# Transformer layer: two gated FFNs around a differential-attention and retention mixer

A Trainium2 kernel in Tile, and a series of changes to it. Each change is traced through the code, then its result is given.

Weights arrive by `nc.sync` DMA, mostly in `raw` and `raw2` tiles, and are split into an F32R high part by ScalarE and a low part by VectorE. Products add high-high, high-low and low-high matmuls in PSUM, in `pm` tiles of two banks or `ps` tiles of one. The mixer projects queries, keys, values and gates in `IN_ORDER` for two halves of the 576 columns, while `pump` slips attention and retention steps in between the matmuls. Many activations live in the sixteen `b` slots, many temporaries in the seven `n2` slots. Tile places all semaphores, and the slot counts of each tag bound how far the work can run ahead.

## The inputs

The reference program's inputs, by name, type and shape:

~~~text
x_prompt: float32 [1, 512, 1024]
x_sample: float32 [1, 64, 1024]
state_ret: float32 [1, 1, 4, 128, 128]
cache_diff_k: float32 [1, 1, 512, 4, 2, 64]
cache_diff_v: float32 [1, 1, 512, 4, 128]
ffn1_pre_g: float32 [1, 1024]
ffn1_w_gate: float32 [1, 1024, 2816]
ffn1_w_up: float32 [1, 1024, 2816]
ffn1_w_down: float32 [1, 2816, 1024]
ffn1_post_g: float32 [1, 1024]
mix_pre_g: float32 [1, 1024]
w_in: float32 [1, 1024, 3584]
ret_norm_g: float32 [1, 4, 128]
diff_lq1: float32 [1, 64]
diff_lk1: float32 [1, 64]
diff_lq2: float32 [1, 64]
diff_lk2: float32 [1, 64]
diff_norm_g: float32 [1, 128]
w_out: float32 [1, 1024, 1024]
mix_post_g: float32 [1, 1024]
ffn2_pre_g: float32 [1, 1024]
ffn2_w_gate: float32 [1, 1024, 2816]
ffn2_w_up: float32 [1, 1024, 2816]
ffn2_w_down: float32 [1, 2816, 1024]
ffn2_post_g: float32 [1, 1024]
~~~

## The kernel

This version passes the check below. Parts that the changes do not touch are left out, as marked.

~~~python
import math
from contextlib import ExitStack
import numpy as np
import concourse.bacc as bacc
import concourse.bass as bass
import concourse.tile as tile
from concourse import mybir
from concourse.bass_utils import run_bass_kernel_spmd
F32 = mybir.dt.float32
F32R = mybir.dt.float32r
AF = mybir.ActivationFunctionType
ALU = mybir.AluOpType
AX = mybir.AxisListType
P = 128
D = 1024
KT = D // P
TP, TS = 512, 64
T = TP + TS
HOFF = (0, 256)
HN = (256, 320)
DFF = 2816
MT = DFF // P
GROUPS = (4, 6, 6, 6)
PLAIN = 4
RENORM_STEPS = 3
HT = T // 2
BIG, IN_FFN = 16, 4
EPS = 1e-6
LAM_INIT = 0.8 - 0.6 * math.exp(-0.3 * 0)
DK = 128
RSCALE = DK ** -0.5
MASKED = -1e30
W_AHEAD = 6
W_BUFS = 12
RK = 2
RAW_BUFS, RAW2_BUFS = 3, 5
FIRST, LAST_FFN, LAST_MIX = 3, 4, 3
PUMP = 18
B_NOW = {2: 2, 4: 0}
QK_BUFS = 5
WARM = 11
V_PS = (("vd", 0),)
N2 = 7
def pair_shuffle(step, rows):
    return [(i ^ step) if i < rows else i for i in range(32)]
NB = (((0, 0, 128), (1, 128, 128)), ((2, 0, 128), (3, 128, 128), (4, 256, 64)))
class Weights:
    LOADS = {"P1": (0,), "P5": (0, 1, 2), "P6": (0, 1, 2), "P3": (0, 1, 2, 3)}
    def __init__(self, nc, raw_pool, w_pool):
        self.nc, self.raw, self.pool, self.raw2 = nc, raw_pool, w_pool, None
        self.parts, self.src, self.loaded, self.done = [], [], [], []
    def add(self, ap, nk, both=False):
        first = len(self.parts)
        for k in range(0, nk, RK):
            self.parts.append(("plain", len(self.src)))
            self.src.append((ap[:, k:k + RK, :], both and len(self.src) % 3 > 0))
        return list(range(first, len(self.parts)))
    def unit(self, ap):
        return {"ap": ap, "load": {}}
    def add_fast(self, unit, name):
        for b in self.LOADS.get(name, ()):
            if b not in unit["load"]:
                unit["load"][b] = len(self.src)
                self.src.append((unit["ap"][b], b in (1, 2)))
        self.parts.append((name, unit))
        return [len(self.parts) - 1]
    def load(self, raw=None):
        ap, second = self.src[len(self.loaded)]
        if raw is None:
            raw = self.raw2.tile([P, 512], F32, tag="raw2", name="raw2") if second else \
                self.raw.tile([P, 512], F32, tag="raw", name="raw")
        self.nc.sync.dma_start(out=raw.rearrange("p (k c) -> p k c", k=ap.shape[1]), in_=ap)
        self.loaded.append(raw)
    def ensure(self, upto, ahead=RAW_BUFS):
        while len(self.done) <= min(upto, len(self.parts) - 1):
            self.part(ahead)
    def part(self, ahead=RAW_BUFS):
        nc = self.nc
        kind, what = self.parts[len(self.done)]
        last = what if kind == "plain" else max(what["load"][b] for b in self.LOADS.get(kind, (0,)))
        while len(self.loaded) < min(last + ahead, len(self.src)) or len(self.loaded) <= last:
            self.load()
        then = None
        if kind == "plain":
            raw = self.loaded[what]
        else:
            block = {b: self.loaded[i] for b, i in what["load"].items() if i < len(self.loaded)}
            tt = nc.vector.tensor_tensor
            if kind == "P5":
                what["sum"] = self.raw2.tile([P, 512], F32, tag="raw2", name="wsum")
                tt(what["sum"], block[1], block[2], ALU.add)
            elif kind == "P6":
                tt(what["sum"], what["sum"], block[0], ALU.subtract)
                then = lambda: tt(block[1], block[0], block[1], ALU.subtract)
            elif kind == "P3":
                tt(what["sum"], block[3], what["sum"], ALU.subtract)
            raw = {"P1": block.get(0), "P7": block.get(1), "P4": block.get(2), "P2": block.get(3)}.get(kind)
            if raw is None:
                raw = what["sum"]
        hi = self.pool.tile([P, 512], F32R, tag="whi", name="whi")
        lo = self.pool.tile([P, 512], F32R, tag="wlo", name="wlo")
        nc.scalar.copy(hi, raw)
        nc.vector.tensor_tensor(lo, raw, hi.bitcast(F32), ALU.subtract)
        if then:
            then()
        self.done.append((hi, lo))
    def get(self, i):
        return [t.rearrange("p (k c) -> p k c", k=RK) for t in self.done[i]]
    def get_fast(self, i):
        return [t.rearrange("p (k c) -> p k c", k=4) for t in self.done[i]]
class Tagged:
    def __init__(self, pool, bufs):
        self.pool, self.bufs = pool, bufs
    def tile(self, shape, dtype, tag, name):
        return self.pool.tile(shape, dtype, tag=tag, name=name, bufs=self.bufs)
class Layer:
    IN_ORDER = [("vd", 0), ("qd", 0), ("kd", 0), ("qd", 1), ("kd", 1), ("vd", 1), ("kr", 0), ("qr", 0), ("vr", 0),
                ("kr", 1), ("qr", 1), ("vr", 1), ("gr", 0), ("gr", 1)]
    def __init__(self, nc, tc, ctx, io):
        self.nc, self.tc, self.io = nc, tc, io
        pool = lambda name, bufs=1, **k: ctx.enter_context(tc.tile_pool(name=name, bufs=bufs, **k))
        self.const = pool("const")
        self.bigs = pool("big", BIG)
        self.rp = pool("rp", 2)
        self.n2 = pool("n2", N2)
        self.w = Weights(nc, pool("raw", RAW_BUFS), pool("w", W_BUFS))
        self.pm = pool("pm", 2, space=bass.MemoryType.PSUM)
        self.ps = pool("ps", 4, space=bass.MemoryType.PSUM)
        self.spill = pool("spill", 1, space=bass.MemoryType.DRAM).tile([P, KT, T], F32, name="xspill")
        self.turn = 0
        self.bg, self.count = [], 0
        self.edges, self.r_pre, self.natural = [], [None, None], False
        self.rnat = [self.const.tile([P, 3], F32, name=f"rnat{i}") for i in range(2)]
    def big(self, name, dtype=F32):
        return self.bigs.tile([P, 2, T], dtype, tag="b", name=name)
    def cut(self, t, half):
        return t[:, :, HOFF[half]:HOFF[half] + HN[half]]
    def pair_tmp(self, half, name, n=None):
        t = self.n2.tile([P, 2, HN[1]], F32, tag="n2", name=name)
        return t[:, :, :n or HN[half]]
    def ps1(self, name):
        return self.ps.tile([P, 512], F32, tag="ps", name=name)
    def split(self, hi, lo, src):
        self.nc.scalar.copy(hi, src)
        self.nc.vector.tensor_tensor(lo, src, hi.bitcast(F32), ALU.subtract)
    def newton(self, out, v, y):
        nc = self.nc
        nc.vector.tensor_tensor(out, y, y, ALU.mult)
        nc.vector.scalar_tensor_tensor(out, v, -0.5, out, ALU.mult, ALU.mult)
        nc.vector.scalar_tensor_tensor(out, out, 1.5, y, ALU.add, ALU.mult)
    def rsqrt(self, out, ssq, scale, tmps):
        nc = self.nc
        v, y = tmps
        m = ssq.shape[0]
        nc.scalar.activation(y, ssq, AF.Abs_reciprocal_sqrt, bias=self.eps[:m], scale=scale)
        nc.vector.tensor_scalar(v, ssq, scale, EPS, ALU.mult, ALU.add)
        self.newton(out, v, y)
    def square(self, acc, half, t, name):
        nc = self.nc
        sq = self.pair_tmp(half, f"sq_{name}")
        nc.scalar.activation(sq, t, AF.Square)
        if acc is None:
            return sq
        nc.vector.tensor_tensor(acc, acc, sq, ALU.add)
        return acc
    def inv_rms(self, half, acc, name, natural=None):
        nc, n = self.nc, HN[half]
        ps = self.ps1(f"ssq_{name}")
        accs = acc
# ... lines 170 to 174 left out
        if natural is not None:
# ... lines 176 to 182 left out
            v = self.const.tile([P, cols], F32, name=f"natv{half}")
            y = self.const.tile([P, cols], F32, name=f"naty{half}")
            for c0, c1, m in ((0, 2, P), (2, 3, TS))[:1 + half]:
                self.rsqrt(out[:m, c0:c1], pn[:m, c0:c1], 1.0 / D, (v[:m, c0:c1], y[:m, c0:c1]))
        r = self.rp.tile([P, HN[1]], F32, tag=f"r{half}", name=f"r_{name}")[:, :n]
# ... lines 188 to 190 left out
    def gain_of(self, g, j, kk):
        return self.gain[:, g, 2 * j + kk:2 * j + kk + 1]
# ... lines 193 to 203 left out
    def set_x(self, tiles):
        self.X = tiles
        self.x = [[self.cut(t, half) for t in tiles] for half in range(2)]
    def reload_x(self, src):
        tiles = [self.big(f"x{j}") for j in range(4)]
        for j, t in enumerate(tiles):
            self.nc.gpsimd.dma_start(out=t, in_=src[:, 2 * j:2 * j + 2, :])
        self.set_x(tiles)
    def pre_rms(self, half, name, natural=None):
        acc = None
        for t in self.x[half]:
            acc = self.square(acc, half, t, name)
        return self.inv_rms(half, acc, name, natural)
    def late_rms(self, half):
        if self.r_pre[half] is None and self.first_hi:
            first, self.first_hi = self.first_hi, None
            with self.tc.issue_after(first.ins):
                self.late_rms(half)
        elif self.r_pre[half] is None:
            self.r_pre[half] = self.pre_rms(half, "pre", (self.rnat[half], NB[half]) if self.natural else None)
# ... lines 224 to 238 left out
    def boundary(self, half, y, acc, pre_g, after):
# ... lines 240 to 244 left out
        for j in range(4):
# ... lines 246 to 255 left out
            else:
                self.pre_pair(half, j, pre_g, h)
                if half == 1 and pre_g == 2:
                    if j % 2 == 0:
                        self.hs.append(self.n2.tile([P, 4, 2, TS], F32R, tag="n2", name="hs"))
# ... lines 261 to 276 left out
    def turn_y(self, y, yn, j, kks=(0, 1)):
        for kk in kks:
            for b in range(2):
                kt = 2 * j + kk
                self.nc.tensor.transpose(yn[b][:, kt // 4, kt % 4 * P:(kt % 4 + 1) * P],
                                         y[j][:, kk, b * P:(b + 1) * P], self.ident)
    def start_natural(self, y):
        self.yn = [self.pm.tile([P, 2, 512], F32, tag="pm", name="yn") for _ in range(2)]
        self.turn_y(y, self.yn, 0)
    def finish_natural(self, y, accs, x):
# ... lines 287 to 296 left out
        r, v, t = (self.const.tile([P, 2], F32, name=f"last{i}") for i in range(3))
# ... lines 298 to 312 left out
    def edge_steps(self, n):
        for _ in range(n):
            if self.edges:
                try:
                    next(self.edges[0])
                except StopIteration:
                    self.edges.pop(0)
    def pump(self, matmuls):
        self.count += matmuls
        while self.count >= PUMP:
            self.count -= PUMP
            self.step()
# ... lines 325 to 331 left out
    def drain(self):
        while self.bg:
            self.step()
    def product(self, pieces, half, rhs, rotate=False, columns=False, between=None):
        nc, n = self.nc, HN[half]
        self.turn = (self.turn + 1) % 3
        if columns or rotate and self.turn == 0:
            banks = [self.ps1("pa"), self.ps1("pb")]
            outs = [b[:, :n] for b in banks]
            parts = [(c, outs[c]) for c in range(2)]
        else:
            ps = self.pm.tile([P, 2, 512], F32, tag="pm", name="pm")
            outs = [ps[:, c, :n] for c in range(2)]
            parts = [(slice(0, 2), ps[:, :, :n])]
        kts = [(i, k) for i in pieces for k in range(RK)]
        for cols in ((0,), (1,)) if columns else ((0, 1),):
            if cols == (1,) and between:
                between()
            for kt, (i, k) in enumerate(kts):
                hi, lo = self.w.get(i)
                rh, rl = rhs(kt)
                for c in cols:
                    cs = slice(c * P, (c + 1) * P)
                    nc.tensor.matmul(outs[c], lhsT=hi[:, k, cs], rhs=rh, start=kt == 0, stop=False)
                    nc.tensor.matmul(outs[c], lhsT=hi[:, k, cs], rhs=rl, start=False, stop=False)
                    nc.tensor.matmul(outs[c], lhsT=lo[:, k, cs], rhs=rh, start=False, stop=kt == len(kts) - 1)
                self.pump(3 * len(cols))
        return parts
    def h_parts(self, h, half):
        s = slice(HOFF[half], HOFF[half] + HN[half])
        return lambda kt: [t[:, kt % 2, s] for t in h[kt // 2]]
    def halves(self, chunks, first, last, swap=False):
        nch = len(chunks)
        order, c = [], 0
        while c < nch:
            size = first if c == 0 else last if c >= nch - last else 1
            group = chunks[c:c + max(size, 1)]
            for half in (1, 0) if swap and c >= nch - last else (0, 1):
                order += [(parts, lambda fn=fn, half=half: fn(half), half) for parts, fn in group]
            c += len(group)
        return order
    def run(self, order, edges=True):
        second = False
        for i, (parts, fn, half) in enumerate(order):
            if half == 1 and not second:
# ... lines 377 to 385 left out
    def renorm(self, g, h, tb, temp):
        nc = self.nc
        X, r = self.X, self.r_pre
        front, back, mid = slice(0, HT), slice(HT, T), slice(HN[0], HT)
        def scale(half, pair):
            for j in (2 * pair, 2 * pair + 1):
                for kk in range(2):
                    t = self.x[half][j][:, kk, :]
                    nc.vector.scalar_tensor_tensor(t, t, self.gain_of(g, j, kk), r[half], ALU.mult, ALU.mult)
                yield
        def again(pair, s):
            for j in (2 * pair, 2 * pair + 1):
                hi, lo = h[j]
                self.split(hi[:, :, s], lo[:, :, s], X[j][:, :, s])
        def sums(i, out, a, b):
            for p in range(2):
                nc.vector.tensor_tensor(out[p], a[p], b[p], ALU.subtract)
                self.split(*(t[:, 2 * p:2 * p + 2, :] for t in tb[i]), out[p])
                yield
# ... lines 405 to 419 left out
    def fast_unit(self, h, tb, done):
# ... lines 421 to 425 left out
        rhs = {"P1": block(0, front), "P2": block(1, front), "P3": block(1, back), "P4": made(3), "P5": made(0),
               "P6": made(1), "P7": made(2)}
        def product(name, part, out, first, last):
            hi, lo = self.w.get_fast(part)
            for k in range(4):
# ... lines 431 to 434 left out
        def step(name, part):
# ... lines 436 to 442 left out
            elif name == "P5":
                st["C"] = self.pm.tile([P, 2, 512], F32, tag="pm", name="C")[:, 0, :HT]
# ... lines 445 to 450 left out
            elif name == "P3":
                product(name, part, st["C"], False, True)
                st["g"] = self.n2.tile([P, T], F32, tag="n2", name="g")
# ... lines 454 to 491 left out
    def ffn(self, f, h, pre_g, post_g, next_g):
# ... lines 493 to 498 left out
        with tc.tile_pool(name=f"ffn{f}", bufs=1) as fp:
            self.w.raw2 = Tagged(fp, RAW2_BUFS)
            tb = []
            def make_tb():
                for i in range(4):
                    if i < IN_FFN // 2:
                        pair = [fp.tile([P, 4, HT], F32R, tag="tb", name="tb", bufs=8 - IN_FFN) for _ in range(2)]
                    else:
                        pair = [self.bigs.tile([P, 4, HT], F32R, tag="b", name="tb") for _ in range(2)]
                    tb.append(pair)
            def a_tile():
                return fp.tile([P, 2, T], F32R, tag="a", name="a", bufs=max(GROUPS))
            def gate_up(m):
                def fn(half):
                    parts = self.product(plan_parts[m], half, self.h_parts(h, half), True)
                    late.append((m, half, parts))
                    if m:
                        while late:
                            gated(*late.pop(0))
                return fn
            def gated(m, half, parts):
                n = HN[half]
                self.late_rms(half)
# ... lines 522 to 531 left out
            def fast(m):
                def done(g):
                    a = act[m] = a_tile()
                    self.split(a[:, 0, :], a[:, 1, :], g)
                return self.fast_unit(h, tb, done)
# ... lines 537 to 561 left out
            def natural_x():
                xn.extend(self.bigs.tile([P, 2, 512], F32, tag="b", name="xn") for _ in range(2))
                self.turn_x(xn)
# ... lines 565 to 591 left out
            def start_renorm():
                make_tb()
                renorm.append(self.renorm(pre_g, h, tb, fp.tile([P, 4, HT], F32, tag="a", name="sums", bufs=max(GROUPS))))
            hook = self.todo
            def at(i, fn):
                old = hook.get(i)
                hook[i] = (lambda: (old(), fn())) if old else fn
# ... lines 599 to 609 left out
    def mixer(self, h, post_g, next_g):
# ... lines 611 to 616 left out
        with ExitStack() as ctx:
            pool = lambda name, bufs=1: ctx.enter_context(tc.tile_pool(name=name, bufs=bufs))
# ... lines 619 to 622 left out
            def tables(kind, half):
                n = HN[half]
                t = rt.tile([P, 2, n], F32, tag=f"rt{half}", name="rt")
                nc.gpsimd.dma_start(out=t, in_=io["rope_" + kind][:, :, HOFF[half]:HOFF[half] + n])
                nc.vector.tensor_tensor(t, t, r[half].unsqueeze(1).broadcast_to([P, 2, n]), ALU.mult)
                rope[kind, half] = t
            def qk_tile(half, name, dtype=F32):
                return qkp.tile([P, 2, HN[half]], dtype, tag=f"q{half}", name=name)
# ... lines 631 to 639 left out
            def project(name, c, half):
                n = HN[half]
                kind = name[-1]
                if name[0] == "v":
                    return natural(name, c, half)
                if name[0] in "qk" and (kind, half) not in rope:
                    tables(kind, half)
                ps = self.product(self.w_in[name, c], half, self.h_parts(h, half))[0][1]
                if name[0] == "g":
                    g = gf = qk_tile(half, "gate")
# ... lines 650 to 654 left out
                t = qk_tile(half, name)
                nc.vector.tensor_tensor(t, a, b, ALU.add)
                for kk in range(2):
                    (q if name[0] == "q" else k)[kind, 2 * c + kk, half] = t[:, kk, :]
                if name == "kd":
                    nc.gpsimd.dma_start(out=io["k_out"][:, 2 * c:2 * c + 2, HOFF[half]:HOFF[half] + n], in_=t)
            def natural(name, c, half):
                kind = name[-1]
                pieces = self.w_in[name, c]
                hp = self.h_parts(h, half)
                for first in range(0, len(NB[half]), 2):
                    blocks = NB[half][first:first + 2]
                    if (name, c) in V_PS:
                        ps = self.ps1("psv").rearrange("p (b d) -> p b d", b=2)
                    else:
                        ps = self.pm.tile([P, 2, 512], F32, tag="pm", name="pmv")
                    if len(blocks) == 1:
                        sample(name, c, pieces, ps)
                        continue
                    for bi, (b, off, m) in enumerate(blocks):
                        kt = 0
                        o = ps[:m, bi, :256]
                        for i in pieces:
                            whi, wlo = self.w.get(i)
                            for kx in range(RK):
                                rh, rl = hp(kt)
                                rh, rl = rh[:, off:off + m], rl[:, off:off + m]
                                nc.tensor.matmul(o, lhsT=rh, rhs=whi[:, kx, :], start=kt == 0, stop=False)
                                nc.tensor.matmul(o, lhsT=rh, rhs=wlo[:, kx, :], start=False, stop=False)
                                nc.tensor.matmul(o, lhsT=rl, rhs=whi[:, kx, :], start=False, stop=kt == KT - 1)
                                kt += 1
                            self.pump(6)
                    self.late_rms(half)
                    t = vp.tile([P, 2, 256], F32, tag="v2", name=name, bufs=4)
                    for bi, (b, off, m) in enumerate(blocks):
                        nc.scalar.activation(t[:m, bi, :], ps[:m, bi, :256], AF.Copy,
                                             scale=self.rnat[half][:m, first + bi:first + bi + 1])
                        for kk in range(2):
                            v[kind, 2 * c + kk, b] = t[:m, bi, kk * P:(kk + 1) * P]
                        if name == "vd":
                            nc.gpsimd.dma_start(out=io["v_out"][b * P:b * P + m, c * 256:(c + 1) * 256],
                                                in_=t[:m, bi, :])
            def sample(name, c, pieces, ps):
                kts = [(i, k) for i in pieces for k in range(RK)]
                for kt, (i, k) in enumerate(kts):
                    for part in range(2):
                        nc.tensor.matmul(ps[:, 0, :256], lhsT=self.hs[kt // 4][:, kt % 4].rearrange("p s t -> p (s t)"),
                                         rhs=self.w.get(i)[part][:, k, :], start=kt == 0 and part == 0,
                                         stop=kt == KT - 1 and part == 1)
                    self.pump(2)
                t = vp.tile([P, 256], F32, tag="v1", name=name, bufs=2)
                nc.scalar.copy(t[:TS, :], ps[TS:P, 0, :256])
                nc.vector.tensor_tensor(t[:TS, :], ps[:TS, 0, :256], t[:TS, :], ALU.add)
                nc.scalar.activation(t[:TS, :], t[:TS, :], AF.Copy, scale=self.rnat[1][:TS, 2:3])
                for kk in range(2):
                    v[name[-1], 2 * c + kk, 4] = t[:TS, kk * P:(kk + 1) * P]
                if name == "vd":
                    nc.gpsimd.dma_start(out=io["v_out"][TP:, c * 256:(c + 1) * 256], in_=t[:TS, :])
            def o_tiles(shared):
                if shared:
                    return [qk_tile(i, "o") for i in range(2)]
                return [op.tile([P, 2, HN[i]], F32, tag=f"o{i}", name="o") for i in range(2)]
            def finish(kind, pair, halves=(0, 1)):
                o = held[kind, pair]
                for half in halves:
                    n = HN[half]
                    sq, vv, yy = (self.pair_tmp(half, "f" + s) for s in ("sq", "v", "y"))
                    of = o[half]
                    nc.scalar.activation(sq, of, AF.Square)
                    yield
                    for kk in range(2):
                        ps = self.ps1("oss")
                        nc.tensor.matmul(ps[:, :n], lhsT=self.ones, rhs=sq[:, kk, :], start=True, stop=True)
                        nc.vector.tensor_scalar(vv[:, kk, :], ps[:, :n], 1.0 / P, EPS, ALU.mult, ALU.add)
                    nc.scalar.activation(yy, vv, AF.Abs_reciprocal_sqrt)
                    self.newton(sq, vv, yy)
                    if kind == "d":
                        nc.vector.scalar_tensor_tensor(sq, of, self.dg, sq, ALU.mult, ALU.mult)
                    else:
                        for kk in range(2):
                            nc.vector.scalar_tensor_tensor(sq[:, kk, :], of[:, kk, :],
                                                           self.rg[:, 2 * pair + kk:2 * pair + kk + 1], sq[:, kk, :],
                                                           ALU.mult, ALU.mult)
                        nc.vector.tensor_tensor(sq, sq, gate[pair, half], ALU.mult)
                    if (kind, pair) == ("r", 0):
                        hi, lo = qk_tile(half, "mhi", F32R), qk_tile(half, "mlo", F32R)
                    else:
                        if (kind, pair) not in mixed:
                            mixed[kind, pair] = (self.big("mhi", F32R), self.big("mlo", F32R))
                        hi, lo = (self.cut(t, half) for t in mixed[kind, pair])
                    self.split(hi, lo, sq)
                    mix[kind, pair, half] = (hi, lo)
            def small(cols, name):
                t = op.tile([P, 2], F32, tag=name, name=name, bufs=2)
                return t[:, :cols]
            def after_norm(t):
                nc.gpsimd.tensor_copy(t[0:1, 0:1], r[0][0:1, 0:1])
            def mat(name):
                return op.tile([P, P], F32, tag="s", name=name, bufs=4)
# ... lines 754 to 761 left out
            def diff_items(hd, o):
                st = {}
                def prompt(qt):
                    half, qi = divmod(qt, 2)
                    nk = P * (qt + 1)
                    def score():
                        if qt == 0:
                            st["kc"] = cp.tile([P, 512], F32, tag="c", name="kc")
                            if hd == 0:
                                after_norm(st["kc"])
                            nc.gpsimd.dma_start(out=st["kc"], in_=io["k_cache"][hd])
                        qt_ = q["d", hd, half]
                        mx, zz, rz = small(2, "mx"), small(2, "zz"), small(2, "rz")
                        p = []
                        scores = [self.ps1("sc") for _ in range(2)]
                        for kh in range(half + 1):
                            kn = min(nk - 256 * kh, 256)
                            for c, ps in enumerate(scores):
                                s = slice(64 * c, 64 * c + 64)
                                nc.tensor.matmul(ps[:, 256 * kh:256 * kh + kn], lhsT=qt_[s, qi * P:(qi + 1) * P],
                                                 rhs=k["d", hd, kh][s, :kn], start=True, stop=True)
                        for c, ps in enumerate(scores):
                            nc.vector.memset(ps[0:64, nk - 64:nk], MASKED)
                            nc.vector.tensor_reduce(mx[:, c:c + 1], ps[:, :nk], AX.X, ALU.max)
                            nc.vector.tensor_scalar(mx[:, c:c + 1], mx[:, c:c + 1], -0.125, None, ALU.mult)
                            pt = pp.tile([P, T], F32, tag="p", name="p")
                            nc.scalar.activation(pt[:, :nk], ps[:, :nk], AF.Exp, bias=mx[:, c:c + 1], scale=0.125,
                                                 accum_out=zz[:, c:c + 1])
                            p.append(pt)
                        nc.vector.reciprocal(rz, zz)
                        nc.vector.tensor_tensor(rz[:, 1:2], rz[:, 1:2], self.neglam, ALU.mult)
                        nc.vector.tensor_scalar(p[0][:, :nk], p[0][:, :nk], rz[:, 0:1], None, ALU.mult)
                        nc.vector.scalar_tensor_tensor(p[0][:, :nk], p[1][:, :nk], rz[:, 1:2], p[0][:, :nk],
                                                       ALU.mult, ALU.add)
                        st["p", qt] = p[0]
                    def transpose():
# ... lines 798 to 801 left out
                        at = st["at", qt] = atp.tile([P, 512], F32, tag="at", name="at")
# ... lines 803 to 813 left out
                def sample():
                    def score():
                        mx, zz, rz = small(2, "mx"), small(2, "zz"), small(2, "rz")
                        pt = st["p", 4] = pp.tile([P, T], F32, tag="p", name="ps")
                        lq = mat("lq")
                        for c in range(2):
                            s, o_ = (slice(64 * i, 64 * i + 64) for i in (c, 1 - c))
                            nc.gpsimd.memset(lq[o_, s], 0.0)
                            nc.vector.tensor_copy(lq[s, s], q["d", hd, 1][s, 256:320])
                        pss = []
                        for c, (rhs, n) in enumerate(((st["kc"], 512), (k["d", hd, 1][:, 256:320], 64))):
                            ps = self.ps1("scs")
                            nc.tensor.matmul(ps[:, :n], lhsT=lq, rhs=rhs, start=True, stop=True)
                            nc.vector.tensor_reduce(mx[:, c:c + 1], ps[:, :n], AX.X, ALU.max)
                            pss.append((ps, n))
                        st["vc"] = cp.tile([P, 4, P], F32, tag="c", name="vc")
                        nc.gpsimd.dma_start(out=st["vc"], in_=io["v_cache"][hd])
                        nc.vector.tensor_tensor(mx[:, 0:1], mx[:, 0:1], mx[:, 1:2], ALU.max)
                        nc.vector.tensor_scalar(mx[:, 0:1], mx[:, 0:1], -0.125, None, ALU.mult)
                        for c, (ps, n) in enumerate(pss):
                            nc.scalar.activation(pt[:, 512 * c:512 * c + n], ps[:, :n], AF.Exp, bias=mx[:, 0:1],
                                                 scale=0.125, accum_out=zz[:, c:c + 1])
                        nc.vector.tensor_tensor(zz[:, 0:1], zz[:, 0:1], zz[:, 1:2], ALU.add)
                        nc.vector.reciprocal(rz[:, 0:1], zz[:, 0:1])
                        nc.vector.tensor_tensor(rz[:, 0:1], rz[:, 0:1], self.lamvec, ALU.mult)
                        e = st["e"] = op.tile([P, 64], F32, tag="e", name="e")
                        nc.vector.tensor_scalar(e, self.twoI, rz[:, 0:1], None, ALU.mult)
                    def transpose():
                        tp = self.ps1("tps")
                        at = st["at", 4] = atp.tile([P, 512], F32, tag="at", name="ats")
                        for kb in range(5):
                            m = P if kb < 4 else TS
                            nc.tensor.matmul(tp[:m, kb * 64:kb * 64 + 64], lhsT=st["p", 4][:, kb * P:kb * P + m],
                                             rhs=st["e"], start=True, stop=True)
                        nc.scalar.copy(at[:, :256], tp[:, :256])
                        nc.scalar.copy(at[:TS, 256:320], tp[:TS, 256:320])
                    def value():
                        av = st["av", 1]
                        for kb in range(5):
                            m = P if kb < 4 else TS
                            lv = st["vc"][:, kb, :] if kb < 4 else v["d", hd, 4]
                            nc.tensor.matmul(av[:, 256:320], lhsT=lv, rhs=st["at", 4][:m, kb * 64:kb * 64 + 64],
                                             start=kb == 0, stop=kb == 4)
                        nc.scalar.copy(o[1][:, hd % 2, :], av[:, :320])
                    return score, None, transpose, value
                return [prompt(0), prompt(1), prompt(2), prompt(3), sample()]
            def ret_items(hd, o):
# ... lines 861 to 863 left out
                def prompt(kb):
                    half, ki = divmod(kb, 2)
                    n = 256 - ki * P
                    def score():
                        if kb == 0:
                            st["dm"] = cp.tile([P, 512], F32, tag="c", name="dm")
                            nc.gpsimd.dma_start(out=st["dm"], in_=io["decay"][hd])
                            st["s0"] = mat("s0")
                            nc.gpsimd.dma_start(out=st["s0"], in_=io["state"][hd])
                            st["qs"] = op.tile([P, TS], F32, tag="e2", name="qs")
                            if hd == 0:
                                after_norm(st["qs"])
                            nc.gpsimd.dma_start(out=st["qs"], in_=io["qdec"][:, hd, :])
                        ps = self.ps1("rs")
                        nc.tensor.matmul(ps[:, :n], lhsT=kblk(kb), rhs=q["r", hd, half][:, ki * P:256],
                                         start=True, stop=True)
                        s = st["s", kb] = pp.tile([P, T], F32, tag="p", name="sd")
                        nc.vector.tensor_tensor(s[:, :n], ps[:, :n], st["dm"][:, :n], ALU.mult)
                        if kb == 2:
                            nc.vector.tensor_tensor(s[:, 256:512], q["r", hd, 1][:, :256], st["dm"][:, 256:512], ALU.mult)
                    def value():
                        s = st["s", kb]
                        if kb == 0:
                            st["av"] = [self.ps1("avA"), self.ps1("avB")]
                        if kb == 2:
                            nc.tensor.matmul(st["av"][1][:, :256], lhsT=st["s1"], rhs=s[:, 256:512], start=True, stop=False)
                        nc.tensor.matmul(st["av"][half][:, ki * P:256], lhsT=vv(kb), rhs=s[:, :n],
                                         start=kb == 0, stop=kb in (1, 3))
                        if kb == 1:
                            centre_in(0)
                    return score, value
                def centre_in(half):
                    raw = st["raw", half] = pp.tile([P, T], F32, tag="p", name="raw")
                    nc.scalar.copy(raw[:, :HN[half]], st["av"][half][:, :HN[half]])
                def centre(half):
                    n = HN[half]
                    pc = self.ps1("cent")
                    nc.tensor.matmul(pc[:, :n], lhsT=self.cent, rhs=st["raw", half][:, :n], start=True, stop=True)
                    nc.scalar.copy(o[half][:, hd % 2, :], pc[:, :n])
                def sample():
                    def score():
                        ps = self.ps1("rss")
                        nc.tensor.matmul(ps[:TS, :TS], lhsT=k["r", hd, 1][:, 256:320], rhs=q["r", hd, 1][:, 256:320],
                                         start=True, stop=True)
                        s = st["ss"] = op.tile([P, TS], F32, tag="e", name="sds")
                        nc.vector.tensor_tensor(s[:TS, :], ps[:TS, :TS], st["dm"][:TS, :TS], ALU.mult)
                        nc.vector.tensor_tensor(st["qs"], q["r", hd, 1][:, 256:320], st["qs"], ALU.mult)
                    def value():
                        av = st["av"][1]
                        nc.tensor.matmul(av[:, 256:320], lhsT=vv(4), rhs=st["ss"][:TS, :], start=True, stop=False)
                        nc.tensor.matmul(av[:, 256:320], lhsT=st["s0"], rhs=st["qs"], start=False, stop=True)
                        centre_in(1)
                        centre(0)
                    return score, value, lambda: centre(1)
                def state_p(first):
                    def turn():
                        kn = st["kn", first] = pp.tile([P, T], F32, tag="p", name="kn")
                        tp = self.ps1("ktp")
                        for i in range(2):
                            nc.tensor.transpose(tp[:, i * P:(i + 1) * P], kblk(first + i), self.ident)
                        for i in range(2):
                            nc.vector.tensor_scalar(kn[:, i * P:(i + 1) * P], tp[:, i * P:(i + 1) * P],
                                                    self.kdec[:, hd, first + i:first + i + 1], None, ALU.mult)
                    def state():
                        ps = self.ps1("st")
                        for i in range(2):
                            nc.tensor.matmul(ps[:, :P], lhsT=st["kn", first][:, i * P:(i + 1) * P], rhs=vv(first + i),
# ... lines 931 to 940 left out
                    def turn():
                        tp = self.ps1("ktps")
                        nc.tensor.transpose(tp[:TS, :P], k["r", hd, 1][:, 256:320], self.ident)
                        kns = st["kns"] = mat("kns")
                        nc.vector.tensor_scalar(kns[:TS, :], tp[:TS, :P], self.kdec[:TS, hd, 4:5], None, ALU.mult)
# ... lines 946 to 954 left out
            def out_proj(j):
                def fn(half):
                    def rhs(kt):
                        kind, hd = ("d", kt) if kt < 4 else ("r", kt - 4)
                        hi, lo = mix[kind, hd // 2, half]
                        return hi[:, hd % 2, :], lo[:, hd % 2, :]
# ... lines 961 to 970 left out
            def heads(kind, pair):
                o = held[kind, pair] = o_tiles((kind, pair) == ("r", 0))
                make = diff_items if kind == "d" else ret_items
                yield from pipeline(make(2 * pair, o) + make(2 * pair + 1, o))
                if kind == "d":
                    yield from finish(kind, pair)
# ... lines 977 to 995 left out
    def build(self):
# ... lines 997 to 1003 left out
        c = lambda shape, name: self.const.tile(shape, F32, name=name)
# ... lines 1005 to 1010 left out
        def load_x(half, j):
            return lambda: nc.sync.dma_start(out=self.x[half][j], in_=self.cut(io["x"][:, 2 * j:2 * j + 2, :], half))
        spares = []
        def spare():
            if not spares:
                t = self.bigs.tile([P, 1024], F32, tag="b", name="raw0")
                spares.extend((t[:, :512], t[:, 512:]))
            return spares.pop()
# ... lines 1019 to 1022 left out
        nc.vector.memset(self.ones, 1.0)
        warm = self.ps1("warm")
        for j in range(WARM):
            nc.tensor.matmul(warm[:, :P], lhsT=self.ones, rhs=self.ones, start=True, stop=True)
        h = []
        for j in range(4):
            self.w.part(0)
            self.pre_pair(0, j, 0, h)
        self.first_hi = self.last_hi
# ... lines 1032 to 1036 left out
        def second_half():
            for j in range(4):
                self.pre_pair(1, j, 0, h)
# ... lines 1040 to 1044 left out
    def constants(self):
        nc, io = self.nc, self.io
        c = lambda shape, name: self.const.tile(shape, F32, name=name)
        cst = c([P, 3, P], "cst")
        nc.sync.dma_start(out=cst, in_=io["consts"])
        self.ident, self.cent = cst[:, 0, :], cst[:, 1, :]
        self.twoI = cst[:, 2, 0:64]
        self.kdec = cst[:, 2, 64:84].rearrange("p (h b) -> p h b", b=5)
        hg = c([P, 5], "hg")
        nc.sync.dma_start(out=hg, in_=io["hgain"])
        self.rg = hg[:, 0:4]
        self.dg = c([P, 1], "dg")
        nc.vector.tensor_scalar(self.dg, hg[:, 4:5], 1.0 - LAM_INIT, None, ALU.mult)
        for g in (1, 5):
            nc.vector.tensor_scalar(self.gain[:, g, :], self.gain[:, g, :], 0.5, None, ALU.mult)
        lam = self.pair_tmp(0, "lam")[:, 0, :].rearrange("p (i d) -> p i d", i=4)
        nc.sync.dma_start(out=lam, in_=io["lam"])
        nc.vector.tensor_tensor(lam[:, 0:2, :], lam[:, 0:2, :], lam[:, 2:4, :], ALU.mult)
        ls = c([P, 2], "ls")
        nc.vector.tensor_reduce(ls, lam[:, 0:2, :], AX.X, ALU.add)
        nc.scalar.activation(ls, ls, AF.Exp)
        self.neglam = c([P, 1], "neglam")
        nc.vector.tensor_tensor(self.neglam, ls[:, 1:2], ls[:, 0:1], ALU.subtract)
        nc.vector.tensor_scalar(self.neglam, self.neglam, -LAM_INIT, None, ALU.add)
        self.lamvec = c([P, 1], "lamvec")
        nc.vector.memset(self.lamvec[0:64, :], 1.0)
        nc.vector.tensor_copy(self.lamvec[64:128, :], self.neglam[64:128, :])
def ret_perm():
    perm = []
    for b in range(4):
        perm += [16 * b + r for r in range(16)] + [64 + 16 * b + r for r in range(16)]
    return np.array(perm)
# ... lines 1077 to 1116 left out
    def cols(w, ncol=256):
        k = w.shape[0] // P
        return w.reshape(k, P, w.shape[1] // ncol, ncol).transpose(2, 1, 0, 3)
# ... lines 1120 to 1152 left out
OUTS = {"y0": (2, P, 2, 512), "y1": (P, KT, 320), "k_out": (P, 4, T), "v_out": (T, 512), "state_p": (4, P, P),
        "state_s": (4, P, P)}
def kernel(**inputs):
# ... lines 1156 to 1158 left out
    for name, a in arrays.items():
        io[name] = nc.dram_tensor("in_" + name, a.shape, mybir.dt.from_np(a.dtype), kind="ExternalInput").ap()
    for name, shape in OUTS.items():
        io[name] = nc.dram_tensor("out_" + name, shape, F32, kind="ExternalOutput").ap()
# ... lines 1163 to 1175 left out
~~~

## The check

Each version is built for the chip and then run in the instruction-level simulator with its race detector on. The run must end, and the outputs must be finite and agree with the reference within bounds. A version can fail by a data race (a PSUM bank conflict among them), a semaphore race, a deadlock, NaN or inf, wrong values, a read of memory that it has not written, or a refusal by the build. The simulator fills memory that was never written with NaN and refuses most reads of bytes that still belong to an earlier tile. Tile gives a tile its slot at its first write; tiles of one tag take their slots in the order in which the code first writes them, while other ready work may be reordered; a deadlock over slots is found when the kernel is built.

## Change 1, to the kernel above

This one passes the check and is taken as given; a later change starts from it.

~~~diff
--- before.py
+++ after.py
@@ -20,8 +20,8 @@
 HN = (256, 320)
 DFF = 2816
 MT = DFF // P
-GROUPS = (4, 6, 6, 6)
-PLAIN = 4
+GROUPS = (3, 4, 5, 5, 5)
+PLAIN = 3
 RENORM_STEPS = 3
 HT = T // 2
 BIG, IN_FFN = 16, 4
@@ -33,7 +33,7 @@
 W_AHEAD = 6
 W_BUFS = 12
 RK = 2
-RAW_BUFS, RAW2_BUFS = 3, 5
+RAW_BUFS, RAW2_BUFS = 3, 7
 FIRST, LAST_FFN, LAST_MIX = 3, 4, 3
 PUMP = 18
 B_NOW = {2: 2, 4: 0}
@@ -53,7 +53,7 @@
         first = len(self.parts)
         for k in range(0, nk, RK):
             self.parts.append(("plain", len(self.src)))
-            self.src.append((ap[:, k:k + RK, :], both and len(self.src) % 3 > 0))
+            self.src.append((ap[:, k:min(k + RK, nk), :], both and len(self.src) % 3 > 0))
         return list(range(first, len(self.parts)))
     def unit(self, ap):
         return {"ap": ap, "load": {}}
@@ -69,7 +69,8 @@
         if raw is None:
             raw = self.raw2.tile([P, 512], F32, tag="raw2", name="raw2") if second else \
                 self.raw.tile([P, 512], F32, tag="raw", name="raw")
-        self.nc.sync.dma_start(out=raw.rearrange("p (k c) -> p k c", k=ap.shape[1]), in_=ap)
+        size = ap.shape[1] * ap.shape[2]
+        self.nc.sync.dma_start(out=raw[:, :size].rearrange("p (k c) -> p k c", k=ap.shape[1]), in_=ap)
         self.loaded.append(raw)
     def ensure(self, upto, ahead=RAW_BUFS):
         while len(self.done) <= min(upto, len(self.parts) - 1):
@@ -82,7 +83,8 @@
             self.load()
         then = None
         if kind == "plain":
-            raw = self.loaded[what]
+            ap = self.src[what][0]
+            raw = self.loaded[what][:, :ap.shape[1] * ap.shape[2]]
         else:
             block = {b: self.loaded[i] for b, i in what["load"].items() if i < len(self.loaded)}
             tt = nc.vector.tensor_tensor
@@ -99,13 +101,16 @@
                 raw = what["sum"]
         hi = self.pool.tile([P, 512], F32R, tag="whi", name="whi")
         lo = self.pool.tile([P, 512], F32R, tag="wlo", name="wlo")
-        nc.scalar.copy(hi, raw)
-        nc.vector.tensor_tensor(lo, raw, hi.bitcast(F32), ALU.subtract)
+        n = raw.shape[1]
+        nc.scalar.copy(hi[:, :n], raw)
+        nc.vector.tensor_tensor(lo[:, :n], raw, hi[:, :n].bitcast(F32), ALU.subtract)
         if then:
             then()
         self.done.append((hi, lo))
     def get(self, i):
         return [t.rearrange("p (k c) -> p k c", k=RK) for t in self.done[i]]
+    def kts(self, i):
+        return self.src[self.parts[i][1]][0].shape[1]
     def get_fast(self, i):
         return [t.rearrange("p (k c) -> p k c", k=4) for t in self.done[i]]
 class Tagged:
@@ -343,7 +348,7 @@
             ps = self.pm.tile([P, 2, 512], F32, tag="pm", name="pm")
             outs = [ps[:, c, :n] for c in range(2)]
             parts = [(slice(0, 2), ps[:, :, :n])]
-        kts = [(i, k) for i in pieces for k in range(RK)]
+        kts = [(i, k) for i in pieces for k in range(self.w.kts(i))]
         for cols in ((0,), (1,)) if columns else ((0, 1),):
             if cols == (1,) and between:
                 between()
~~~

## Change 2, to the kernel above

~~~diff
--- before.py
+++ after.py
@@ -135,8 +135,8 @@
         return self.bigs.tile([P, 2, T], dtype, tag="b", name=name)
     def cut(self, t, half):
         return t[:, :, HOFF[half]:HOFF[half] + HN[half]]
-    def pair_tmp(self, half, name, n=None):
-        t = self.n2.tile([P, 2, HN[1]], F32, tag="n2", name=name)
+    def pair_tmp(self, half, name, n=None, dtype=F32):
+        t = self.n2.tile([P, 2, HN[1]], dtype, tag="n2", name=name)
         return t[:, :, :n or HN[half]]
     def ps1(self, name):
         return self.ps.tile([P, 512], F32, tag="ps", name=name)
@@ -718,13 +718,17 @@
                 o = held[kind, pair]
                 for half in halves:
                     n = HN[half]
-                    sq, vv, yy = (self.pair_tmp(half, "f" + s) for s in ("sq", "v", "y"))
+                    sq = self.pair_tmp(half, "fsq")
                     of = o[half]
                     nc.scalar.activation(sq, of, AF.Square)
+                    hi, lo = (self.pair_tmp(half, "f" + s, dtype=F32R) for s in ("hi", "lo"))
+                    self.split(hi, lo, sq)
                     yield
+                    vv, (yy, out) = sq, (self.pair_tmp(half, "f" + s) for s in ("y", "o"))
                     for kk in range(2):
                         ps = self.ps1("oss")
-                        nc.tensor.matmul(ps[:, :n], lhsT=self.ones, rhs=sq[:, kk, :], start=True, stop=True)
+                        nc.tensor.matmul(ps[:, :n], lhsT=self.ones_r, rhs=hi[:, kk, :], start=True, stop=False)
+                        nc.tensor.matmul(ps[:, :n], lhsT=self.ones_r, rhs=lo[:, kk, :], start=False, stop=True)
                         nc.vector.tensor_scalar(vv[:, kk, :], ps[:, :n], 1.0 / P, EPS, ALU.mult, ALU.add)
                     nc.scalar.activation(yy, vv, AF.Abs_reciprocal_sqrt)
                     self.newton(sq, vv, yy)
@@ -893,12 +897,15 @@
                             centre_in(0)
                     return score, value
                 def centre_in(half):
-                    raw = st["raw", half] = pp.tile([P, T], F32, tag="p", name="raw")
-                    nc.scalar.copy(raw[:, :HN[half]], st["av"][half][:, :HN[half]])
+                    raw = st["raw", half] = self.n2.tile([P, 2, HN[1]], F32R, tag="n2", name="raw")
+                    n = HN[half]
+                    self.split(raw[:, 0, :n], raw[:, 1, :n], st["av"][half][:, :n])
                 def centre(half):
                     n = HN[half]
                     pc = self.ps1("cent")
-                    nc.tensor.matmul(pc[:, :n], lhsT=self.cent, rhs=st["raw", half][:, :n], start=True, stop=True)
+                    for part in range(2):
+                        nc.tensor.matmul(pc[:, :n], lhsT=self.cent_r, rhs=st["raw", half][:, part, :n],
+                                         start=part == 0, stop=part == 1)
                     nc.scalar.copy(o[half][:, hd % 2, :], pc[:, :n])
                 def sample():
                     def score():
@@ -1049,6 +1056,9 @@
         nc.sync.dma_start(out=cst, in_=io["consts"])
         self.ident, self.cent = cst[:, 0, :], cst[:, 1, :]
         self.twoI = cst[:, 2, 0:64]
+        self.ones_r, self.cent_r = (self.const.tile([P, P], F32R, name=n) for n in ("ones_r", "cent_r"))
+        nc.scalar.copy(self.ones_r, self.ones)
+        nc.scalar.copy(self.cent_r, self.cent)
         self.kdec = cst[:, 2, 64:84].rearrange("p (h b) -> p h b", b=5)
         hg = c([P, 5], "hg")
         nc.sync.dma_start(out=hg, in_=io["hgain"])
~~~

The change runs the `finish` sums and the `centre` matmuls on F32R high and low parts, moves `raw` into the `n2` pool, and lets `vv` share the tile of `sq`. Two things are to be checked: whether `n2`'s seven slots are released in the order that `raw` and the `finish` tiles need, and whether `newton` still reads `v` intact after its first write to `out`.

`n2` has seven slots. One pass of `finish` first writes `sq`, `hi` and `lo`, then, past the `yield`, `yy`; the tile bound to `out` is never written, so it takes no slot. The matmuls into `oss` are the last readers of `hi` and `lo` and stand ahead of the first write of `yy`. Each `raw` is read by `centre`, which writes PSUM and `o`. None of these readers needs an `n2` tile first written behind the one it reads, and `sq`, `hi`, `lo` and `yy` fit in the seven slots together, so the slots come free.

`vv, (yy, out) = sq, (self.pair_tmp(half, "f" + s) for s in ("y", "o"))` makes `vv` the tile of `sq`, and the call is `self.newton(sq, vv, yy)`. In `newton`, `out` and `v` are then the same bytes. The first instruction stores y·y over the mean square. The second forms -0.5·y²·y² where -0.5·v·y² is meant.

For v = 0.25 and y = 2 the factor becomes 2·(1.5 - 8) = -13 in place of 2. It scales every `o` that enters `mix`, so `y0` and `y1` are wrong, while `k_out` and `v_out` bypass `finish`.

Verdict: it gives wrong values.

Result: the version gave wrong values.

~~~text
output 0 (1, 512, 1024): relative error 1.328e+00 (under 2e-2 is asked for); farthest at (0, 464, 708): -7.397478103637695 for 7.839871406555176
output 1 (1, 64, 1024): relative error 1.327e+00 (under 2e-2 is asked for); farthest at (0, 41, 675): -7.354055404663086 for 6.715823173522949
output 2 (1, 1, 4, 128, 128): relative error 1.128e-06 (under 2e-2 is asked for); farthest at (0, 0, 3, 76, 116): 1.4836697578430176 for 1.483675241470337
output 3 (1, 1, 512, 4, 2, 64): relative error 8.269e-07 (under 2e-2 is asked for); farthest at (0, 0, 269, 0, 0, 38): 2.317746162414551 for 2.3177525997161865
output 4 (1, 1, 512, 4, 128): relative error 8.293e-07 (under 2e-2 is asked for); farthest at (0, 0, 404, 3, 108): 1.8537356853485107 for 1.8537425994873047
[cut]
~~~

## Change 3, to the kernel above

~~~diff
--- before.py
+++ after.py
@@ -664,10 +664,7 @@
                 hp = self.h_parts(h, half)
                 for first in range(0, len(NB[half]), 2):
                     blocks = NB[half][first:first + 2]
-                    if (name, c) in V_PS:
-                        ps = self.ps1("psv").rearrange("p (b d) -> p b d", b=2)
-                    else:
-                        ps = self.pm.tile([P, 2, 512], F32, tag="pm", name="pmv")
+                    ps = self.pm.tile([P, 2, 512], F32, tag="pm", name="pmv")
                     if len(blocks) == 1:
                         sample(name, c, pieces, ps)
                         continue
@@ -685,7 +682,7 @@
                                 kt += 1
                             self.pump(6)
                     self.late_rms(half)
-                    t = vp.tile([P, 2, 256], F32, tag="v2", name=name, bufs=4)
+                    t = vp.tile([P, 2, 256], F32, tag=f"v2{c}", name=name, bufs=2)
                     for bi, (b, off, m) in enumerate(blocks):
                         nc.scalar.activation(t[:m, bi, :], ps[:m, bi, :256], AF.Copy,
                                              scale=self.rnat[half][:m, first + bi:first + bi + 1])
~~~

The change takes the `psv` tile of the first value projection from `pm` instead of `ps`, and splits the tag `v2` with four slots into `v20` and `v21` with two each. Two things are to be checked: whether each `pm` slot is freed without depending on work behind the next `pm` tile, and whether the readers of the `vd` tiles release each `v2` slot before the `vr` tiles need it.

`pm` holds two tiles of `[P, 2, 512]`, four of PSUM's eight banks, and `ps` holds the other four. `natural` fills a `pm` tile, block `bi` in its own bank, calls `self.late_rms(half)` and drains the tile with `nc.scalar.activation` before its loop takes the next one; `sample` drains its own tile too. The drain waits on `self.rnat[half]`. In their printed lines `pre_rms` and `inv_rms` make that with `n2`, `ps`, `const` and `rp` tiles, and the pumped scores use `self.ps1`. By these lines the `pm` slot of a value projection waits on no matmul into a later `pm` tile.

Each `(name, c)` first writes two `v2` tiles, one per half, because the sample block goes to `v1`. By `IN_ORDER` tag `v20` serves `("vd", 0)` twice and then `("vr", 0)` twice, and `v21` does the same for c = 1. A `vd` tile is read by the `v_out` store and by `diff_items` of heads 2c and 2c + 1. Their scores take `qd` and `kd` of the same c, both ahead of `("vr", c)`, and nothing of kind `"r"`. Those readers end without the `vr` tile, and two slots per tag suffice.

Verdict: it passes the check.

Result: the version passed the check.

## Change 4, on top of change 1

~~~diff
--- before.py
+++ after.py
@@ -83,8 +83,7 @@
             self.load()
         then = None
         if kind == "plain":
-            ap = self.src[what][0]
-            raw = self.loaded[what][:, :ap.shape[1] * ap.shape[2]]
+            raw = self.loaded[what]
         else:
             block = {b: self.loaded[i] for b, i in what["load"].items() if i < len(self.loaded)}
             tt = nc.vector.tensor_tensor
@@ -101,9 +100,8 @@
                 raw = what["sum"]
         hi = self.pool.tile([P, 512], F32R, tag="whi", name="whi")
         lo = self.pool.tile([P, 512], F32R, tag="wlo", name="wlo")
-        n = raw.shape[1]
-        nc.scalar.copy(hi[:, :n], raw)
-        nc.vector.tensor_tensor(lo[:, :n], raw, hi[:, :n].bitcast(F32), ALU.subtract)
+        nc.scalar.copy(hi, raw)
+        nc.vector.tensor_tensor(lo, raw, hi.bitcast(F32), ALU.subtract)
         if then:
             then()
         self.done.append((hi, lo))
~~~

The change makes `part` split all 512 columns of a plain weight piece into `hi` and `lo`, whatever number of columns its load filled. Two things are to be checked: whether every column of `raw` that the copy and the subtraction read has been written in that tile, and whether `product` keeps the columns past the loaded k-tile out of its matmuls through `kts`.

A `raw` or `raw2` tile is `[P, 512]`, and `load` writes only `raw[:, :size]` with `size = ap.shape[1] * ap.shape[2]`. A plain source is `ap[:, k:min(k + RK, nk), :]`. For a group of 3 the loop gives k = 0 and k = 2, and the second slice is one k-tile of 256 columns, so columns 256 to 511 of its tile get no write.

`part` now takes `raw = self.loaded[what]`, and `nc.scalar.copy(hi, raw)` reads all 512 columns. Where the pieces of a group of 3 are added back to back, such short sources stand two indices apart and run through every residue of 3, and with `both` set `both and len(self.src) % 3 > 0` puts two of three in `raw2`. Half of that tile is unwritten or still an earlier tile's bytes, and the simulator refuses either. The copy meets this first; the subtraction needs `hi` and reads the same columns.

`product` loops over `range(self.w.kts(i))`, which is 1 for a short piece, so its matmuls read only `hi[:, 0, cs]` and `lo[:, 0, cs]`. On a chip the leftover columns would reach no matmul; only the simulator's rule is broken.

Verdict: it reads memory that it has not written, or goes out of bounds.

Result: the version read memory that it had not written, or went out of bounds.

~~~text
RuntimeError: Attempt to read data for sbuf tensor raw2_256 (id: 54) accessed memory that's partially uninitialized
~~~
